# Last layer's final combine: the residual of the second token block moved into the PSUM accumulation of the last expert's placed rows

A Trainium2 kernel in raw Bass, reviewed for correctness before it was run.

## The reference

~~~python
import math
import jax, jax.numpy as jnp
from jax import lax
import numpy as np
D_MODEL = 1024
BATCH = 1
SEQ = 256
DEPTH = 2
GRID_W = 64
CTX_LEN = 256
EPS = 1e-6
N_MOD = 6
HEAD_DIM = 64
N_Q_HEADS = 8
N_KV_HEADS = 2
Q_PER_KV = N_Q_HEADS // N_KV_HEADS
WINDOW = 128
ATTN_BLOCK = 128
BAND = 3 * ATTN_BLOCK
ROPE_BASE = 10000.0
FNET_GROUPS = 4
FNET_GROUP_DIM = 128
FNET_WIDTH = FNET_GROUPS * FNET_GROUP_DIM
HYENA_WIDTH = 512
HYENA_ORDER = 2
SHORT_CONV = 3
FILTER_EMB = 33
FILTER_BANDS = (FILTER_EMB - 1) // 2
FILTER_HIDDEN = 64
DECAY_TARGET = 1e-2
FAST_DECAY_PCT = 0.3
SLOW_DECAY_PCT = 1.5
ATTN_WIDTH = N_Q_HEADS * HEAD_DIM
KV_WIDTH = N_KV_HEADS * HEAD_DIM
N_BRANCHES = 3
Q_OFF = 0
K_OFF = Q_OFF + ATTN_WIDTH
V_OFF = K_OFF + KV_WIDTH
F_OFF = V_OFF + KV_WIDTH
H_OFF = F_OFF + FNET_WIDTH
G_OFF = H_OFF + (HYENA_ORDER + 1) * HYENA_WIDTH
IN_WIDTH = G_OFF + N_BRANCHES * D_MODEL
N_EXPERTS = 16
N_GROUPS = 4
EXPERTS_PER_GROUP = N_EXPERTS // N_GROUPS
TOP_K = 2
EXPERT_FF = 1024
EXPERT_BLOCK = 128
kernel_name = 'hybrid_gated_attn_fnet_hyena_moe_dit'
def rms_norm(x, g):
    xf = x.astype(jnp.float32)
    y = xf * lax.rsqrt(jnp.mean(xf * xf, axis=-1, keepdims=True) + EPS)
    return (y * g.astype(jnp.float32)).astype(x.dtype)
def modulate(h, shift, scale):
    return h * (1 + scale) + shift
def axial_rope(x, rows, cols):
    n_freq = HEAD_DIM // 4
    freqs = ROPE_BASE ** (-jnp.arange(n_freq, dtype=jnp.float32) / n_freq)
    def rotate(xa, pos):
        ang = pos.astype(jnp.float32)[:, None] * freqs
        cos = jnp.cos(ang)[None, :, None, :]
        sin = jnp.sin(ang)[None, :, None, :]
        x1, x2 = xa[..., :n_freq], xa[..., n_freq:]
        return jnp.concatenate([x1 * cos - x2 * sin, x1 * sin + x2 * cos], axis=-1)
    half = HEAD_DIM // 2
    out = jnp.concatenate([rotate(x[..., :half], rows), rotate(x[..., half:], cols)], axis=-1)
    return out.astype(x.dtype)
def banded_attention(q, k, v, kc, vc, sink):
    bsz, n = q.shape[:2]
    nb = n // ATTN_BLOCK
    scale = HEAD_DIM ** -0.5
    qb = q.reshape(bsz, nb, ATTN_BLOCK, N_KV_HEADS, Q_PER_KV, HEAD_DIM)
    pad = ((0, 0), (ATTN_BLOCK, ATTN_BLOCK), (0, 0), (0, 0))
    def band(t):
        tb = jnp.pad(t, pad).reshape(bsz, nb + 2, ATTN_BLOCK, N_KV_HEADS, HEAD_DIM)
        return jnp.concatenate([tb[:, :-2], tb[:, 1:-1], tb[:, 2:]], axis=2)
    kb, vb = band(k), band(v)
    s_band = jnp.einsum('bnqhgd,bnkhd->bnhgqk', qb, kb).astype(jnp.float32) * scale
    qpos = jnp.arange(n, dtype=jnp.int32).reshape(nb, ATTN_BLOCK)
    kpos = (jnp.arange(nb, dtype=jnp.int32)[:, None] - 1) * ATTN_BLOCK + jnp.arange(BAND, dtype=jnp.int32)[None, :]
    kp = kpos[:, None, :]
    valid = (kp >= 0) & (kp < n) & (jnp.abs(kp - qpos[:, :, None]) <= WINDOW)
    s_band = jnp.where(valid[None, :, None, None], s_band, jnp.finfo(jnp.float32).min)
    s_ctx = jnp.einsum('bnqhgd,bchd->bnhgqc', qb, kc).astype(jnp.float32) * scale
    s_sink = jnp.broadcast_to(sink.astype(jnp.float32).reshape(1, 1, N_KV_HEADS, Q_PER_KV, 1, 1),
                              s_band.shape[:-1] + (1,))
    p = jax.nn.softmax(jnp.concatenate([s_band, s_ctx, s_sink], axis=-1), axis=-1)
    n_ctx = kc.shape[1]
    p_band = p[..., :BAND].astype(v.dtype)
    p_ctx = p[..., BAND:BAND + n_ctx].astype(v.dtype)
    o = jnp.einsum('bnhgqk,bnkhd->bnqhgd', p_band, vb) + jnp.einsum('bnhgqc,bchd->bnqhgd', p_ctx, vc)
    return o.reshape(bsz, n, ATTN_WIDTH)
def context_attention(q, kc, vc, sink):
    bsz, n = q.shape[:2]
    scale = HEAD_DIM ** -0.5
    qg = q.reshape(bsz, n, N_KV_HEADS, Q_PER_KV, HEAD_DIM)
    s = jnp.einsum('bqhgd,bkhd->bhgqk', qg, kc).astype(jnp.float32) * scale
    s_sink = jnp.broadcast_to(sink.astype(jnp.float32).reshape(1, N_KV_HEADS, Q_PER_KV, 1, 1), s.shape[:-1] + (1,))
    p = jax.nn.softmax(jnp.concatenate([s, s_sink], axis=-1), axis=-1)[..., :-1]
    o = jnp.einsum('bhgqk,bkhd->bqhgd', p.astype(vc.dtype), vc)
    return o.reshape(bsz, n, ATTN_WIDTH)
def fourier_mix(u):
    bsz, n, _ = u.shape
    ug = u.astype(jnp.float32).reshape(bsz, n, FNET_GROUPS, FNET_GROUP_DIM)
    y = jnp.fft.fft2(ug, axes=(1, 3), norm='ortho').real
    return y.reshape(bsz, n, FNET_WIDTH).astype(u.dtype)
def short_conv(u, w, b):
    up = jnp.pad(u, ((0, 0), (1, 1), (0, 0)))
    return up[:, :-2] * w[0] + up[:, 1:-1] * w[1] + up[:, 2:] * w[2] + b
def hyena_filters(n, w1, b1, freq, w2, b2, w3):
    pos = jnp.arange(n, dtype=jnp.float32)
    t = pos / max(n - 1, 1)
    omega = 2.0 * math.pi * pos / n
    bands = jnp.linspace(1e-4, FILTER_BANDS - 1, FILTER_BANDS, dtype=jnp.float32)
    feats = jnp.concatenate([t[:, None], jnp.cos(omega[:, None] * bands), -jnp.sin(omega[:, None] * bands)], axis=-1)
    h = jnp.sin(freq * (feats @ w1 + b1))
    h = jnp.sin(freq * (h @ w2 + b2))
    h = (h @ w3).reshape(n, HYENA_ORDER, 2, HYENA_WIDTH)
    deltas = jnp.abs(jnp.linspace(math.log(DECAY_TARGET) / SLOW_DECAY_PCT, math.log(DECAY_TARGET) / FAST_DECAY_PCT,
                                  HYENA_WIDTH, dtype=jnp.float32))
    h = h * jnp.exp(-t[:, None] * deltas)[:, None, None, :]
    fwd, bwd = h[:, :, 0], h[:, :, 1]
    k = jnp.concatenate([fwd, jnp.zeros_like(fwd[:1]), bwd[:0:-1]], axis=0)
    return k / jnp.sum(jnp.abs(k), axis=0, keepdims=True)
def fft_long_conv(u, k):
    n = u.shape[1]
    uf = jnp.fft.rfft(u, n=2 * n, axis=1)
    kf = jnp.fft.rfft(k, n=2 * n, axis=0)
    return jnp.fft.irfft(uf * kf[None], n=2 * n, axis=1)[:, :n]
def hyena_mix(u, conv_w, conv_b, filt, hyena_bias):
    n = u.shape[1]
    z = short_conv(u, conv_w, conv_b).astype(jnp.float32)
    v, x1, x2 = jnp.split(z, HYENA_ORDER + 1, axis=-1)
    k = hyena_filters(n, *filt)
    bias = hyena_bias.astype(jnp.float32)
    y = v
    for o, gate in enumerate((x1, x2)):
        y = gate * (fft_long_conv(y, k[:, o]) + y * bias[o])
    return y.astype(u.dtype)
def mix_tokens(p, kc, vc, pos, sink, conv_w, conv_b, filt, hyena_bias, w_ba, w_bf, w_bh, w_out):
    bsz, n, _ = p.shape
    q = p[..., Q_OFF:K_OFF].reshape(bsz, n, N_Q_HEADS, HEAD_DIM)
    if pos is None:
        ya = context_attention(q, kc, vc, sink)
    else:
        rows, cols = pos
        k = p[..., K_OFF:V_OFF].reshape(bsz, n, N_KV_HEADS, HEAD_DIM)
        v = p[..., V_OFF:F_OFF].reshape(bsz, n, N_KV_HEADS, HEAD_DIM)
        ya = banded_attention(axial_rope(q, rows, cols), axial_rope(k, rows, cols), v, kc, vc, sink)
    yf = fourier_mix(p[..., F_OFF:H_OFF])
    yh = hyena_mix(p[..., H_OFF:G_OFF], conv_w, conv_b, filt, hyena_bias)
    ga, gf, gh = jnp.split(jax.nn.sigmoid(p[..., G_OFF:]), N_BRANCHES, axis=-1)
    merged = ga * (ya @ w_ba) + gf * (yf @ w_bf) + gh * (yh @ w_bh)
    return merged @ w_out
def moe_ffn(h, w_router, b_router, w_gate, w_up, w_down):
    shape = h.shape
    tok = h.reshape(-1, D_MODEL)
    n_tok = tok.shape[0]
    aff = jax.nn.sigmoid((tok @ w_router).astype(jnp.float32))
    biased = (aff + b_router.astype(jnp.float32)).reshape(n_tok, N_GROUPS, EXPERTS_PER_GROUP)
    group_score = lax.top_k(biased, TOP_K)[0].sum(axis=-1)
    g_sel = jnp.argmax(group_score, axis=-1).astype(jnp.int32)
    in_group = jnp.take_along_axis(biased, g_sel[:, None, None], axis=1)[:, 0]
    e_idx = g_sel[:, None] * EXPERTS_PER_GROUP + lax.top_k(in_group, TOP_K)[1]
    w_sel = jnp.take_along_axis(aff, e_idx, axis=1)
    w_sel = w_sel / jnp.sum(w_sel, axis=-1, keepdims=True)
    n_asg = n_tok * TOP_K
    flat_e = e_idx.reshape(-1)
    flat_tok = jnp.repeat(jnp.arange(n_tok, dtype=jnp.int32), TOP_K)
    order = jnp.argsort(flat_e)
    se = flat_e[order]
    counts = jnp.bincount(flat_e, length=N_EXPERTS)
    padded = (counts + EXPERT_BLOCK - 1) // EXPERT_BLOCK * EXPERT_BLOCK
    pad_end = jnp.cumsum(padded)
    pad_start = pad_end - padded
    start = jnp.cumsum(counts) - counts
    dest = pad_start[se] + jnp.arange(n_asg, dtype=jnp.int32) - start[se]
    n_rows = -(-n_asg // EXPERT_BLOCK) * EXPERT_BLOCK + N_EXPERTS * EXPERT_BLOCK
    n_blk = n_rows // EXPERT_BLOCK
    row_tok = jnp.full((n_rows,), n_tok, jnp.int32).at[dest].set(flat_tok[order])
    row_w = jnp.zeros((n_rows,), jnp.float32).at[dest].set(w_sel.reshape(-1)[order])
    blk_expert = jnp.minimum(
        jnp.searchsorted(pad_end, jnp.arange(n_blk, dtype=pad_end.dtype) * EXPERT_BLOCK, side='right'),
        N_EXPERTS - 1)
    tok_pad = jnp.concatenate([tok, jnp.zeros((1, D_MODEL), tok.dtype)], axis=0)
    xs = tok_pad[row_tok].reshape(n_blk, EXPERT_BLOCK, D_MODEL)
    def expert_block(args):
        xb, e = args
        hb = jax.nn.silu(xb @ w_gate[e]) * (xb @ w_up[e])
        return hb @ w_down[e]
    ys = lax.map(expert_block, (xs, blk_expert)).reshape(n_rows, D_MODEL)
    out = jnp.zeros((n_tok + 1, D_MODEL), ys.dtype).at[row_tok].add(ys * row_w[:, None].astype(ys.dtype))
    return out[:n_tok].reshape(shape)
def setup_inputs(seed: int = 0) -> dict:
    key = jax.random.key(seed)
    ks = jax.random.split(key, 32)
    D = D_MODEL
    L = DEPTH
    def nrm(k, shape, scale):
        return scale * jax.random.normal(k, shape, jnp.float32)
    return {
        'x': nrm(ks[0], (BATCH, SEQ, D), 1.0),
        'c': nrm(ks[1], (BATCH, D), 1.0),
        'ctx': nrm(ks[2], (BATCH, CTX_LEN, D), 1.0),
        'c_ctx': nrm(ks[3], (D,), 1.0),
        'w_mod': nrm(ks[4], (L, D, N_MOD * D), 0.5 * D ** -0.5),
        'b_mod': nrm(ks[5], (L, N_MOD * D), 0.02),
        'norm_mix': 1.0 + nrm(ks[6], (L, D), 0.02),
        'norm_ffn': 1.0 + nrm(ks[7], (L, D), 0.02),
        'w_in': nrm(ks[8], (L, D, IN_WIDTH), D ** -0.5),
        'attn_sink': nrm(ks[9], (L, N_Q_HEADS), 0.5),
        'conv_w': nrm(ks[10], (L, SHORT_CONV, (HYENA_ORDER + 1) * HYENA_WIDTH), SHORT_CONV ** -0.5),
        'conv_b': nrm(ks[11], (L, (HYENA_ORDER + 1) * HYENA_WIDTH), 0.02),
        'filt_w1': nrm(ks[12], (L, FILTER_EMB, FILTER_HIDDEN), FILTER_EMB ** -0.5),
        'filt_b1': nrm(ks[13], (L, FILTER_HIDDEN), 0.02),
        'filt_freq': 1.0 + nrm(ks[14], (L, FILTER_HIDDEN), 0.02),
        'filt_w2': nrm(ks[15], (L, FILTER_HIDDEN, FILTER_HIDDEN), FILTER_HIDDEN ** -0.5),
        'filt_b2': nrm(ks[16], (L, FILTER_HIDDEN), 0.02),
        'filt_w3': nrm(ks[17], (L, FILTER_HIDDEN, HYENA_ORDER * 2 * HYENA_WIDTH), FILTER_HIDDEN ** -0.5),
        'hyena_bias': nrm(ks[18], (L, HYENA_ORDER, HYENA_WIDTH), 0.5),
        'w_branch_attn': nrm(ks[19], (L, ATTN_WIDTH, D), ATTN_WIDTH ** -0.5),
        'w_branch_fnet': nrm(ks[20], (L, FNET_WIDTH, D), FNET_WIDTH ** -0.5),
        'w_branch_hyena': nrm(ks[21], (L, HYENA_WIDTH, D), HYENA_WIDTH ** -0.5),
        'w_out': nrm(ks[22], (L, D, D), D ** -0.5),
        'w_router': nrm(ks[23], (D, N_EXPERTS), D ** -0.5),
        'b_router': nrm(ks[24], (N_EXPERTS,), 0.01),
        'w_exp_gate': nrm(ks[25], (L, N_EXPERTS, D, EXPERT_FF), D ** -0.5),
        'w_exp_up': nrm(ks[26], (L, N_EXPERTS, D, EXPERT_FF), D ** -0.5),
        'w_exp_down': nrm(ks[27], (L, N_EXPERTS, EXPERT_FF, D), EXPERT_FF ** -0.5),
        'norm_final': 1.0 + nrm(ks[28], (D,), 0.02),
    }
def reference(x, c, ctx, c_ctx, w_mod, b_mod, norm_mix, norm_ffn, w_in, attn_sink, conv_w, conv_b,
              filt_w1, filt_b1, filt_freq, filt_w2, filt_b2, filt_w3, hyena_bias,
              w_branch_attn, w_branch_fnet, w_branch_hyena, w_out,
              w_router, b_router, w_exp_gate, w_exp_up, w_exp_down, norm_final):
    bsz, n_lat, _ = x.shape
    n_ctx = ctx.shape[1]
    ROWS = n_lat // GRID_W
    rows = jnp.repeat(jnp.arange(ROWS, dtype=jnp.int32), GRID_W)
    cols = jnp.tile(jnp.arange(GRID_W, dtype=jnp.int32), ROWS)
    xl, xc = x, ctx
    silu_c = jax.nn.silu(c)
    silu_cc = jax.nn.silu(c_ctx)
    for l in range(DEPTH):
        last = l == DEPTH - 1
        mod_l = jnp.split(silu_c @ w_mod[l] + b_mod[l], N_MOD, axis=-1)
        mod_c = jnp.split(silu_cc @ w_mod[l] + b_mod[l], N_MOD, axis=-1)
        sh1, sc1, g1, sh2, sc2, g2 = [m[:, None, :] for m in mod_l]
        csh1, csc1, cg1, csh2, csc2, cg2 = mod_c
        filt = (filt_w1[l], filt_b1[l], filt_freq[l], filt_w2[l], filt_b2[l], filt_w3[l])
        mixer_weights = (attn_sink[l], conv_w[l], conv_b[l], filt, hyena_bias[l],
                         w_branch_attn[l], w_branch_fnet[l], w_branch_hyena[l], w_out[l])
        hl = modulate(rms_norm(xl, norm_mix[l]), sh1, sc1)
        hc = modulate(rms_norm(xc, norm_mix[l]), csh1, csc1)
        if last:
            kv_c = hc @ w_in[l][:, K_OFF:F_OFF]
        else:
            pc = hc @ w_in[l]
            kv_c = pc[..., K_OFF:F_OFF]
        kc = kv_c[..., :KV_WIDTH].reshape(bsz, n_ctx, N_KV_HEADS, HEAD_DIM)
        vc = kv_c[..., KV_WIDTH:].reshape(bsz, n_ctx, N_KV_HEADS, HEAD_DIM)
        pl = hl @ w_in[l]
        xl = xl + g1 * mix_tokens(pl, kc, vc, (rows, cols), *mixer_weights)
        if not last:
            xc = xc + cg1 * mix_tokens(pc, kc, vc, None, *mixer_weights)
        experts = (w_exp_gate[l], w_exp_up[l], w_exp_down[l])
        h2l = modulate(rms_norm(xl, norm_ffn[l]), sh2, sc2)
        xl = xl + g2 * moe_ffn(h2l, w_router, b_router, *experts)
        if not last:
            h2c = modulate(rms_norm(xc, norm_ffn[l]), csh2, csc2)
            xc = xc + cg2 * moe_ffn(h2c, w_router, b_router, *experts)
    return rms_norm(xl, norm_final)
_drawn_inputs = setup_inputs
def setup_inputs(seed=0):
    import zlib
    import numpy as np
    out = dict(_drawn_inputs(seed))
    spreads = {}
    factors = {'norm_mix': 2.902,
     'attn_sink': 64.0,
     'conv_b': 8.0,
     'filt_b1': 8.0,
     'filt_freq': 8.0,
     'filt_b2': 5.009,
     'norm_final': 7.356}
    for name, (base, spread) in spreads.items():
        noise = np.random.default_rng([zlib.crc32(name.encode()), seed]).standard_normal(out[name].shape)
        drawn = base * np.exp(spread * noise) if base else spread * noise
        out[name] = __import__('jax').numpy.asarray(drawn.astype(out[name].dtype))
    for name, factor in factors.items():
        out[name] = (out[name] * factor).astype(out[name].dtype)
    return out
~~~

## The kernel before

This version passed the check below.

Parts that the change does not touch are left out, as marked.

~~~python
from contextlib import ExitStack
import numpy as np
import concourse.bass as bass
from concourse import mybir
F32 = mybir.dt.float32
F32R = mybir.dt.float32r
I32 = mybir.dt.int32
ALU = mybir.AluOpType
ACT = mybir.ActivationFunctionType
AX = mybir.AxisListType
P = 128
D = 1024
KB = D // P
SEQ = 256
DEPTH = 2
HD = 64
NH = 8
NKV = 2
NE = 16
EPS = 1e-6
HY = 512
CH = 512
SLOT = KB * CH
HALF = SLOT // 2
N_RAW, N_SPLIT = 6, 3
N_BANK = 7
MOD_BANK = 7
EARLY_BANK = 5
UNIT = 4 * CH
PER_EXPERT = 12
PER_LAYER = PER_EXPERT * NE
W_OFF = {"q": 0, "kv": 512, "f": 768, "v": 1280, "x1": 1792, "x2": 2304, "ga": 2816, "gf": 3840, "gh": 4864}
ROWS_PER_PART = 64
FREQ = SEQ // 2 + 1
OVER_BLOCKS = [3, 1]
MAGIC = 12582912.0
TWO_PI = (6.28125, 0.0019350051879882812, 3.019915981956753e-07)
INV_2PI = 0.15915494309189535
PI = 3.1415925
HALF_ROWS = P + 2
C_ID, C_TRI, C_ONE = 0, 128, 256
C_DFT = 384
C_INV = C_DFT + 2 * 6 * P
C_ROPE = C_INV + 4 * SEQ
C_MASK = C_ROPE + 2 * 4 * HD
C_EXP = C_MASK + 2 * 512
C_END = C_EXP + 64
K_ID, K_TRI, K_ONE = 0, 128, 256
K_DFT = 384
K_HY = K_DFT + 2 * 4 * P
K_ROPE = K_HY + 2 * 4 * P
K_MASK = K_ROPE + 2 * 4 * HD
K_EXP = K_MASK + 2 * 512
K_END = K_EXP + 64
# ... lines 55 to 61 left out
GOT_EARLY = [1, 3]
GOT_LATE = [2, 3]
def first_chunk(l):
    T = tokens_of(l)
# ... lines 66 to 82 left out
def plan_jobs(l):
    T = tokens_of(l)
    S = list(range(len(T) // 2))
# ... lines 86 to 170 left out
FILTER_STEPS = 8
GROUPS = [(l, part) for l in range(DEPTH) for part in range(3)]
SCALE_ROWS = [(2, 3), (), (0, 1)]
BIAS_LOADS = [4 + len(SCALE_ROWS[part]) for _, part in GROUPS]
UNITS_BEFORE = [0, KB, 5 * KB, 6 * KB]
SUMS = [{(1, "g", 2): 2, (2, "g", 2): 3, (2, "b", 4): 4}, {(2, "g", 5): 5}]
RIDES = (1, 4, 7, 10, 13, 16, 18)
def unit_buffer(u):
    return 0 if u < 2 * KB else (u - (2 * KB if u < 5 * KB else 5 * KB)) % 3
UNITS_IN = [[u for u in range(KB, 6 * KB) if unit_buffer(u) == i] for i in range(3)]
ADD_AT = [{(0, "first", 0): 16, (0, "first", 1): 17, (0, "b", 1): 18, (0, "b", 3): 19, (0, "pre", 0): 20, (0, "taken", 0): 21,
# ... lines 182 to 187 left out
VECTORS = {2: 2, 3: 2, 4: 1, 5: 1}
ADDED = {}
for _u in range(2 * KB, 6 * KB):
    ADDED[_u] = ADDED.get(_u - 1, 0) + VECTORS[_u // KB]
OPENING = [("filter", 0, 0), ("filter", 0, 1), ("unit", 0), ("filter", 0, 2), ("unit", 1), ("unit", 2), ("filter", 0, 3),
           ("unit", 3), ("unit", 4), ("filter", 0, 4), ("unit", 5), ("filter", 0, 6), ("unit", 6), ("unit", 7),
           ("group", 0), ("filter", 0, 5), ("filter", 0, 7)]
def mirrored_constants():
# ... lines 196 to 221 left out
    const[:, K_EXP:K_END] = np.tile(np.arange(NE), 4)[None]
# ... lines 223 to 225 left out
def hybrid_kernel(nc, A, out):
# ... lines 227 to 236 left out
    DONE = {n: i + 1 for i, n in enumerate(order)}
    TAKEN, seen = {}, {"act": 0, "dve": 0}
    for n in order:
        seen[taker[n]] += 1
        TAKEN[n] = seen[taker[n]]
    def w_in(l, name, n, cols):
        o = W_OFF[name] + n * CH
        return A["w_in"][l, :, o:o + cols].rearrange("(k p) n -> p k n", p=P)
# ... lines 245 to 270 left out
    SPLIT = [(key, last) for key, _, last in mix if key[0] in ("in", "g", "b", "o")]
    SPLIT_NO = {key: i for i, (key, _) in enumerate(SPLIT)}
    ctx = ExitStack()
    with ctx:
        def sb(name, shape, dt=F32):
            return ctx.enter_context(nc.sbuf_tensor(name, shape, dt))
        def sem(name):
            return ctx.enter_context(nc.semaphore(name))
        bank = [ctx.enter_context(nc.psum_tensor(f"bank{i}", [P, 512], F32)) for i in range(8)]
# ... lines 280 to 300 left out
        M = 3 * SLOT
# ... lines 302 to 339 left out
        PT = work[:, 3120:5168].rearrange("p (i g k n) -> p i g k n", i=2, g=2, k=4)
# ... lines 341 to 419 left out
        spec_dram = nc.dram_tensor("spec_dram", (DEPTH, P, 2 * 4 * HY), F32, kind="Internal").ap()
        x_dram = nc.dram_tensor("x_dram", (P * 2, D), F32, kind="Internal").ap()
        mod_dram = nc.dram_tensor("mod_dram", (DEPTH, 2, 6, D), F32, kind="Internal").ap()
        hp_dram = nc.dram_tensor("hp_dram", (DEPTH * 2, 2 * HALF_ROWS, 3 * HY), F32, kind="Internal").ap()
        ys_dram = nc.dram_tensor("ys_dram", (P * NE, D), F32, kind="Internal").ap()
        ys_over = [nc.dram_tensor(f"ys_over{l}", (P * NE * OVER_BLOCKS[l], D), F32, kind="Internal").ap()
                   for l in range(DEPTH)]
        h2_of = [nc.dram_tensor(f"h2_dram{l}", (P * len(tokens_of(l)), D), F32, kind="Internal").ap() for l in range(DEPTH)]
        row_tok_of = [nc.dram_tensor(f"row_tok{l}", (P * ROWS_PER_PART, 1), I32, kind="Internal").ap()
# ... lines 429 to 532 left out
        T_BEFORE = [0, 4]
        SQUARES = [0, 4, 8, 12, 14]
        ROOTS = [0, 1, 5, 7, 9]
        ROWS_AT = {(0, 0): 0, (0, 1): 4, (1, 0): 8, (1, 1): 12}
        N_SMALL = 16 * 4
# ... lines 538 to 550 left out
        def expert_w(l, name, e, n):
# ... lines 552 to 554 left out
            return w[l, bass.ds(e, 1), :, n * CH:(n + 1) * CH].rearrange("o (k p) n -> p (o k) n", p=P)
        def slot(s, cols=CH):
            return ring[:, s * SLOT:s * SLOT + KB * cols].rearrange("p (k n) -> p k n", k=KB)
        def quarter_w(l, name, e, q):
# ... lines 559 to 575 left out
        EXPERT_CHUNKS = (("w_exp_gate", 0), ("w_exp_up", 0), ("w_exp_gate", 1), ("w_exp_up", 1),
                         ("w_exp_down", 0), ("w_exp_down", 1))
        EXPERT_W = ("w_exp_gate", "w_exp_up", "w_exp_down")
# ... lines 579 to 732 left out
        def _(pool):
# ... lines 734 to 800 left out
            for l in range(DEPTH):
                T = tokens_of(l)
# ... lines 803 to 880 left out
                if l + 1 == DEPTH:
                    nc.gpsimd.memset(ys[:, 1, :], 0.0).then_inc(zero_rows, 1)
                    pool.wait_ge(zero_rows, 1)
                    pool.dma_start(ys_rows[:, NE - 1, :], ys[:, 1, :]).then_inc(zero_rows_stored, 16)
                for e in range(2, NE + 2 if l + 1 < DEPTH else NE + 1):
                    if e < NE:
# ... lines 887 to 895 left out
                    pool.wait_ge(ys_took, 2 * (Lb + e - 1))
                    pool.dma_start(ys_rows[:, e - 2, :], ys[:, e % 2, :]).then_inc(ys_stored[e % 2], 16)
                o = over[l]
                def gather_end(done):
# ... lines 900 to 923 left out
                with pool.If(busiest > P):
# ... lines 925 to 928 left out
                    with pool.Fori(0, OVER_BLOCKS[l]) as b:
                        with pool.Fori(0, NE) as e:
# ... lines 931 to 935 left out
                            pool.indirect_dma_start(xs[:, 0, :], None, h2_of[l][:, :],
                                                    bass.IndirectOffsetOnAxis(ap=idx_over[:, 0:1], axis=0))\
                                .then_inc(o["xs"], 16)
                            pool.wait_ge(o["ys"], k + 1)
                            pool.wait_ge(o["pace"], k * 2 + 2)
                            nc.gpsimd.tensor_tensor(pace, pace, pace, ALU.subtract).then_inc(o["pace"], 1)
# ... lines 942 to 947 left out
                def gather_outputs(tbs, done, v):
                    for tb in tbs:
                        k = T.index(tb)
                        for i2, got in ((0, got_a), (1, got_b)):
                            pool.indirect_dma_start(got[:, k, :], None, ys_dram[:, :],
                                                    bass.IndirectOffsetOnAxis(ap=idx_tok[:, i2, tb:tb + 1], axis=0),
                                                    bounds_check=P * NE - 1, oob_is_err=False).then_inc(got_loaded[k], 16)
                    with pool.If(busiest > P):
                        for tb in tbs:
# ... lines 957 to 970 left out
                if l + 1 < DEPTH:
# ... lines 972 to 978 left out
                    for tb in range(2):
                        pool.wait_ge(combined, tb + 1)
                        pool.dma_start(x_dram[tb * P:(tb + 1) * P, :], x[:, tb, :]).then_inc(x_stored[tb], 16)
                    store_spectra(l + 1)
# ... lines 983 to 987 left out
        def _(act):
# ... lines 989 to 1017 left out
            def split_high(key):
                c = SPLIT_NO[key]
                s, v = slot_at[key]
                for q in range(4):
# ... lines 1022 to 1024 left out
                    elif key[0] == "o" and key[2] == 1:
                        T = tokens_of(key[1])
# ... lines 1027 to 1032 left out
                    cols, n = quarter(key, q)
                    nc.scalar.activation(high_of(key, q)[:, 0:n], ring[:, cols], ACT.Copy).then_inc(split_hi, 1)
                    yield
            def high_parts(l, tb, half, name, out_sem):
# ... lines 1037 to 1081 left out
            for l in range(DEPTH):
                T = tokens_of(l)
# ... lines 1084 to 1091 left out
                def late_square(tb):
                    act.wait_ge(combined, T_BEFORE[l - 1] + tb + 1)
                    square_of(2 * l, tb, tb, got_a[:, tb, :])
                hstage = hstages[l]
# ... lines 1096 to 1196 left out
                S = len(T) // 2
# ... lines 1198 to 1360 left out
                if l + 1 < DEPTH:
# ... lines 1362 to 1367 left out
                    filter_step(l + 1, 5)
                    squares(2 * (l + 1), range(2), lambda k: act.wait_ge(combined, T_BEFORE[l] + k + 1))
                    root(2 * (l + 1), 0, 2)
                    filter_step(l + 1, 7)
            nc.scalar.activation(c_raw[:, 1, 0:1], c_raw[:, 1, 0:1], ACT.Sqrt)
            for k in range(2):
                act.wait_ge(combined, T_BEFORE[1] + k + 1)
                square_of(4, k, k, hrow[:, k, :])
                root(4, k, 1, k)
        @block.vector
        def _(dve):
# ... lines 1379 to 1456 left out
            def tap_norm(l, o):
                b = take(("fn", l, o))
                nc.vector.reciprocal(rcol[l][:, o, :], b[:, 0:4]).then_inc(dve_took, 1)
                dve.wait_ge(dve_took, took[0])
                TT(norm_at[l][o], ident.unsqueeze(1).broadcast_to([P, 4, P]),
                   rcol[l][:, o, :].unsqueeze(2).broadcast_to([P, 4, P]), ALU.mult).then_inc(norm_spread, 1)
            def modulated(row, k, tb):
# ... lines 1464 to 1484 left out
            def inverse_rms(ph, at, nt, n=0):
                cols = slice(at, at + nt)
                s0, s1, s2, s3, s4 = (stat[:, i, cols] for i in range(5))
                dve.wait_ge(squared, SQUARES[ph] + at + nt)
                nc.vector.tensor_scalar(s1, s0, 1.0 / D, EPS, ALU.mult, ALU.add).then_inc(var_ready, 1)
# ... lines 1490 to 1495 left out
            def split_low(key):
                for q in range(4):
                    dve.wait_ge(split_hi, 4 * SPLIT_NO[key] + q + 1)
                    cols, n = quarter(key, q)
                    TT(m_lo[:, cols], ring[:, cols], high_of(key, q)[:, 0:n].bitcast(F32), ALU.subtract).then_inc(split_lo, 1)
                    yield
            def first_rows(low):
# ... lines 1503 to 1535 left out
            def first_norm(l, low=()):
                ph = 2 * l
                dve.wait_ge(ab_loaded, 32 * (ph + 1))
                T = tokens_of(l)
# ... lines 1540 to 1553 left out
            def late_norm(l, low):
                inverse_rms(2 * l, 2, 2, 1)
                for tb in late_rows(l):
                    next(low)
                    dve.wait_ge(mm_done, DONE[("hT", l, 0, tb - 2, 1)])
                    modulated(hrow[:, tb % 2, :], tb, tb)
            def add_last(l, k, tb):
                for n in range(2):
                    dve.wait_ge(last_placed, 2 * k + n + 1)
                    xt = x[:, tb, n * CH:(n + 1) * CH]
                    TT(xt, xt, bank[4 + 2 * k + n][:, :], ALU.add).then_inc(last_added, 1)
                dve.wait_ge(last_added, 2 * k + 2)
            def combine_last(l, k, tb):
                dve.wait_ge(got_loaded[k], 32 * (l + 1))
                link(nc.vector.scalar_tensor_tensor(out=x[:, tb, :], in0=end_a[:, k, :], scalar=w_tok[:, 0, k:k + 1],
                                                    in1=x[:, tb, :], op0=ALU.mult, op1=ALU.add))
                nc.vector.scalar_tensor_tensor(out=x[:, tb, :], in0=end_b[:, k, :], scalar=w_tok[:, 1, k:k + 1],
                                               in1=x[:, tb, :], op0=ALU.mult, op1=ALU.add).then_inc(combined, 1)
                dve.wait_ge(combined, T_BEFORE[l] + k + 1)
            def combine(l, k, tb):
                dve.wait_ge(g_loaded, 16 * (2 * l + 2))
# ... lines 1575 to 1577 left out
                ga, gb = got_a[:, k, :], got_b[:, k, :]
                link(nc.vector.scalar_tensor_tensor(out=gb, in0=gb, scalar=w_tok[:, 1, k:k + 1], in1=ga,
                                                    op0=ALU.mult, op1=ALU.add))
                link(TT(gb, gb, G_bc[:, tb // 2, :], ALU.mult))
                TT(x[:, tb, :], x[:, tb, :], gb, ALU.add).then_inc(combined, 1)
                dve.wait_ge(combined, T_BEFORE[l] + k + 1)
            def rotate(row, tb, nh, j):
                w = nh * HD
# ... lines 1586 to 1602 left out
            for l in range(DEPTH):
                T = tokens_of(l)
# ... lines 1605 to 1736 left out
                S = nt // 2
# ... lines 1738 to 1783 left out
                for br in range(3):
                    for i in range(2):
                        add_unit(l, br, "first", i)
                    for q, _ in enumerate(split_low(("g", l, br, 1)) if br else ()):
                        if l == 0 and q == 2:
                            modulation(br + 1)
# ... lines 1790 to 1794 left out
                    add_unit(l, br, "low", 0)
                    for q, _ in enumerate(split_low(("b", l, br))):
                        add_unit(l, br, "b", q)
                    for i in range(2):
# ... lines 1799 to 1840 left out
                dve.wait_ge(x_loaded, (64, 80)[l])
                for k, tb in enumerate(T):
                    for n in range(2):
                        b = take(("o", l, n, tb))
# ... lines 1845 to 1931 left out
                def shares():
# ... lines 1933 to 1940 left out
                    link(TT(r(14), r(14), r(10), ALU.mult))
                    link(nc.vector.tensor_reduce(w_tok[:, 0, 0:nt], r16(13), AX.X, ALU.add))
                    link(nc.vector.tensor_reduce(w_tok[:, 1, 0:nt], r16(14), AX.X, ALU.add))
                    yield
                    if l + 1 == DEPTH:
# ... lines 1946 to 1972 left out
                def take_ys(e, par):
# ... lines 1974 to 1978 left out
                    for n in range(2):
                        gated(ys[:, par, n * CH:(n + 1) * CH], n, down_at(e)).then_inc(ys_took, 1)
                def hidden(e):
                    dve.wait_ge(silu_done, e * 2 + (2 * Lb + 2))
# ... lines 1983 to 1987 left out
                def low_of(bk, hi, lo, half, par, made, out_sem, v):
                    dve.wait_ge(made, v)
                    part = slice(4 * half, 4 * half + 4)
                    TT(lo[:, par, part, :], bk[:, :].rearrange("p (k n) -> p k n", k=4),
                       hi[:, par, part, :].bitcast(F32), ALU.subtract).then_inc(out_sem, 1)
# ... lines 1993 to 2026 left out
                    expert(i * 2, 0)
                    expert(i * 2 + 1, 1)
                expert(NE - 2, 0)
                expert(NE - 1, 1)
                take_ys(NE - 2, 0)
                low(NE, 10)
                low(NE, 11)
                if l + 1 < DEPTH:
                    filter_step(l + 1, 0)
                    filter_step(l + 1, 1)
                o = over[l]
                dve.wait_ge(dve_took, TAKEN[("tot", l)])
                busiest = dve.value_load(most[0:1, 0:1], min_val=0, max_val=512)
                take_ys(NE - 1, 1)
                with dve.If(busiest > P):
                    dve.wait_ge(ys_stored[0], 8 * (Lb + NE))
                    with dve.Fori(0, OVER_BLOCKS[l] * NE) as k:
                        dve.wait_ge(o["s"], k + 1)
                        for n in range(2):
                            t = TT(hexp[:, n, :], bank[3 + 2 * n][:, :], silu[:, n, :], ALU.mult)
                        t.then_inc(o["h"], 1)
                        dve.wait_ge(o["d"], k + 1)
                        for n in range(2):
                            t = gated(ys[:, 0, n * CH:(n + 1) * CH], n)
                        t.then_inc(o["ys"], 1)
                    if l + 1 == DEPTH:
                        dve.wait_ge(got_ready, GOT_EARLY[l])
                if l + 1 < DEPTH:
                    low = split_low(("in", l + 1, "v"))
                    made = taps(l + 1, 0)
                    for _ in low:
                        next(made)
                    for _ in made:
                        pass
                    filter_step(l + 1, 3)
                    filter_step(l + 1, 4)
                    for k in range(2):
                        combine(l, k, T[k])
                    filter_step(l + 1, 5)
                    filter_step(l + 1, 6)
                    inverse_rms(2 * (l + 1), 0, 2)
                    dve.wait_ge(ab_loaded, 32 * (2 * (l + 1) + 1))
                    modulated(hrow[:, 0, :], 0, 0)
                    filter_step(l + 1, 7)
                else:
                    for k, tb in enumerate(T):
                        add_last(l, k, tb)
                    for k, tb in enumerate(T):
                        combine_last(l, k, tb)
            dve.wait_ge(final_loaded, 16)
            for tb in range(2):
                inverse_rms(4, tb, 1, tb)
                nc.vector.scalar_tensor_tensor(out=final_rows[:, tb, :], in0=x[:, tb, :], scalar=stat[:, 3, tb:tb + 1],
                                               in1=final_w, op0=ALU.mult, op1=ALU.mult).then_inc(final_ready, 1)
        @block.tensor
        def _(pe):
            at = [0]
            def begin(*name):
                i = at[0]
                assert order[i] == name, (order[i], name)
                if i >= N_BANK:
                    old = order[i - N_BANK]
                    pe.wait_ge(act_took if taker[old] == "act" else dve_took, TAKEN[old])
                at[0] += 1
                return bank[i % N_BANK]
            def mm(o, a, b, first, last):
                return nc.tensor.matmul(o, a, b, start=first, stop=last)
            def keep_busy(b, n):
                for _ in range(n):
                    mm(b[:, 0:2 * P], ident, dft[:, 0, 0:2, :].rearrange("p b m -> p (b m)"), True, True)
            def turn(dst, src, n):
                for j in range(n):
                    ins = nc.tensor.transpose(dst[:, j * P:(j + 1) * P], src[:, j * P:(j + 1) * P], ident)
                return ins
            unit = [0]
            def modulation():
                u = unit[0]
                unit[0] += 1
                g, k = u // KB, u % KB
                src, loaded, v = unit_at(u)
                if u == 0:
                    pe.wait_ge(c_ready, 1)
                if k == 0 and g:
                    pe.wait_ge(mod_made, g)
                pe.wait_ge(loaded, v)
                for j in range(4):
                    ins = nc.tensor.matmul(bank[MOD_BANK][32 * j:32 * (j + 1), :],
                                           c_act[:, k, :], src[:, j * CH:(j + 1) * CH], start=k == 0, stop=k == KB - 1,
                                           tile_position=(0, 32 * j))
                ins.then_inc(unit_used, 1)
            def sum_units(g):
                pe.wait_ge(mod_made, g)
                pe.wait_ge(unit_added, ADDED[KB * g + KB - 1])
                n = len(unit_sums[g])
                for i, part in enumerate(unit_sums[g]):
                    by = picks[i] if n > 1 else ones[:, 0:2]
                    for j in range(4):
# ... lines 2124 to 2129 left out
            def taps(l, o):
                pe.wait_ge(hid_ready, l + 1)
                pe.wait_ge(taps_loaded[l], 48)
                for sign in (1, 0):
                    for tt in range(2):
                        b = begin("f3", l, o, sign, tt)
                        mm(b[:, :], hid[l][:, 3 - sign, tt * P:(tt + 1) * P], w3[l][:, o, :], True, True).then_inc(mm_done, 1)
            def tap_norm(l, o):
                pe.wait_ge(abs_ready, 4 * l + 2 * o + 2)
# ... lines 2139 to 2143 left out
            def tap_spectra(l, o):
                for k, (blk, sign) in enumerate(((FR0, 0), (FR1, 0), (FI0, 1), (FI1, 1))):
                    if k == spread_at(l):
                        pe.wait_ge(norm_spread, 2 * l + o + 1)
                        b = begin("fr", l, o)
                        mm(b[:, :], ones, norm_at[l][o].rearrange("p j n -> p (j n)"), True, True).then_inc(mm_done, 1)
                    b = begin("fk", l, o, k)
                    for tt in range(2):
                        ins = mm(b[:, :], dft[:, tt, blk, :], filt_pm[l][o][:, sign, tt, :], tt == 0, tt == 1)
                    ins.then_inc(mm_done, 1)
            def filter_step(l, g):
                if g == 0:
                    pe.wait_ge(filt_loaded[l], 64)
                    b = begin("fl", l, 1)
                    if l:
                        b = bank[EARLY_BANK]
                    mm(b[0:64, 0:SEQ], w1[l], feats[l], True, True).then_inc(mm_done, 1)
                elif g == 1:
                    pe.wait_ge(sin_out, 2 * l + 1)
                    b = begin("fl", l, 2)
                    if l:
                        b = bank[EARLY_BANK - 1]
                    mm(b[:, 0:SEQ], w2[l], hid[l][0:64, 2, :], True, True).then_inc(mm_done, 1)
                elif g in (2, 3):
                    taps(l, g - 2)
# ... lines 2169 to 2175 left out
            b = begin("fc")
            mm(b[:, 0:3 * DEPTH], frows.rearrange("p h n -> p (h n)"), frow_id, True, True).then_inc(mm_done, 1)
            for kind, *what in OPENING:
                if kind == "unit":
# ... lines 2180 to 2183 left out
            for l in range(DEPTH):
                T = tokens_of(l)
# ... lines 2186 to 2198 left out
                def part_products(b, lo, tb, key, q, last):
                    hi = high_of(key, q)
                    cols, n = quarter(key, q)
                    c = n // 2
                    for k in range(2):
                        kk = 2 * q + k
                        th, tl = hT_hi[:, kk, tb * P:(tb + 1) * P], lo[:, tb, kk, :]
                        wh = hi[:, k * c:(k + 1) * c]
                        wl = m_lo[:, cols.start + k * c:cols.start + (k + 1) * c]
                        mm(b[:, 0:c], th, wh, kk == 0, False)
                        mm(b[:, 0:c], th, wl, False, False)
                        ins = mm(b[:, 0:c], tl, wh, False, kk == KB - 1)
                    if q == 3:
                        ins.then_inc(mm_done, 1)
                    elif last:
                        ins.then_inc(split_used, 1)
                def project(key, names, tbs, lo=hT_lo, ready=None, behind_first=()):
                    n0 = 4 * SPLIT_NO[key]
                    if ready is None:
                        banks = []
                        for q in range(4):
                            pe.wait_ge(split_lo, n0 + q + 1)
                            for k, tb in enumerate(tbs):
                                if q == 0:
                                    banks.append(begin(*names[k]))
# ... lines 2224 to 2267 left out
                for s in range(nt // 2):
                    for g in range(5):
# ... lines 2270 to 2277 left out
                        if g > 0:
                            pe.wait_ge(act_took, TAKEN[("fp", l, s, g - 1)])
                            b = begin("fy", l, s, g - 1)
                            cos, sin = pq[:, (g - 1) % 2, 0:FREQ], pq[:, (g - 1) % 2, FREQ:2 * FREQ]
                            mm(b[:, 0:P], four_d[:, 0:P], cos[:, 0:P], True, False)
                            mm(b[:, 0:P], four_d[:, P:2 * P], sin[:, 0:P], False, True)
                            mm(b[:, P:SEQ], four_d[:, 0:P], cos[:, 1:FREQ], True, False)
                            mm(b[:, P:SEQ], four_d[:, 2 * P:3 * P], sin[:, 1:FREQ], False, True)\
                                .then_inc(mm_done, 1)
                    if (l, s) == (0, 0):
# ... lines 2288 to 2291 left out
                for i in range(len(pairs) + 3):
                    if i < len(pairs):
                        tb, j = pairs[i]
                        keys = slice(0, 512) if tb < 2 else slice(256, 512)
                        both = [begin("sc", l, tb, j, g) for g in range(NKV)]
                        for g, b in enumerate(both):
                            rows = slice(g * HD, (g + 1) * HD)
                            mm(b[:, 0:keys.stop - keys.start], qT[rows, j, tb * P:(tb + 1) * P], kT[rows, keys],
                               True, True).then_inc(mm_done, 1)
                    if l == 0 and i in RIDES:
                        modulation()
# ... lines 2303 to 2308 left out
                    if i >= 3:
# ... lines 2310 to 2312 left out
                        b = begin("pv", l, tb, j)
                        for n, k in enumerate(kb):
                            for g in range(NKV):
                                at_d = g * HD
# ... lines 2317 to 2321 left out
                def spectrum(o, s):
                    for blk in (FR0, FI0, FR1, FI1):
# ... lines 2324 to 2328 left out
                        if o and blk == FI0:
                            pe.wait_ge(y_ready, 2 * T_BEFORE[l] + 2 * (s + 1))
                        mm(b[:, :], to_freq[:, blk, :], z[:, 2 * s + blk // 2, 0, :], True, True).then_inc(mm_done, 1)
                def halves(o, s):
                    for odd in (1, 0):
# ... lines 2334 to 2358 left out
                for br in range(3):
# ... lines 2360 to 2364 left out
                    for n in range(2):
                        banks = []
                        for q in range(4):
                            pe.wait_ge(split_lo, 4 * SPLIT_NO[("b", l, br)] + q + 1)
                            cols, _ = quarter(("b", l, br), q)
                            wh = m_hi[:, q, n * CH:(n + 1) * CH]
                            wl = m_lo[:, cols.start + n * CH:cols.start + (n + 1) * CH]
                            for k, tb in enumerate(T):
                                if q == 0:
                                    banks.append(begin("b", l, br, n, tb))
                                b = banks[k]
                                th, tl = (t[:, q, tb * P:(tb + 1) * P] for t in (branch_hi, branch_lo[br]))
                                mm(b[:, :], th, wh, q == 0, False)
                                mm(b[:, :], th, wl, False, False)
                                ins = mm(b[:, :], tl, wh, False, q == 3)
                                if q == 3:
                                    ins.then_inc(mm_done, 1)
                            if q < 3 and n == 1:
                                ins.then_inc(split_used, 1)
                            ride(l, br, "b", 4 * n + q)
                for k, tb in enumerate(T):
                    pe.wait_ge(merged_ready, 2 * T_BEFORE[l] + nt + k + 1)
                    for half in range(2):
# ... lines 2388 to 2410 left out
                b = begin("slots", l)
                mm(b[:, 0:P], ones, tri, True, True).then_inc(mm_done, 1)
                b = begin("cnt", l)
                keep_busy(b, 12 if nt == 4 else 10)
# ... lines 2415 to 2454 left out
                def product(bk, hi, lo, e, p, par):
                    pe.wait_ge(lo_done, ready_at(e, p) + Wb)
                    i = position(e, p) % N_SPLIT
                    for k in range(2):
                        kk = 2 * (p % 4) + k
                        first = p % 4 == 0 and k == 0
                        for n in range(2):
                            cols = slice(k * D + n * CH, k * D + (n + 1) * CH)
                            mm(bk[n][:, :], hi[:, par, kk, :], w_hi[:, i, cols], first, False)
                            mm(bk[n][:, :], hi[:, par, kk, :], w_lo[:, i, cols], False, False)
                        for n in range(2):
                            cols = slice(k * D + n * CH, k * D + (n + 1) * CH)
                            ins = mm(bk[n][:, :], lo[:, par, kk, :], w_hi[:, i, cols], False, p % 4 == 3 and k == 1)
                    ins.then_inc(w_used, 1)
                def gate_up(e, par):
# ... lines 2470 to 2506 left out
                gate_up(0, 0)
                def expert(e, par, last=False):
                    gate_up(e, par)
                    down(e - 1, 1 - par, 0)
# ... lines 2511 to 2514 left out
                        filter_step(l + 1, 0)
                    down(e - 1, 1 - par, 1)
                expert(1, 1)
                with pe.Fori(0, NE // 2 - 2) as i:
                    expert(i * 2 + 2, 0)
                    expert(i * 2 + 3, 1)
                expert(NE - 2, 0)
                expert(NE - 1, 1, last=True)
                down(NE - 1, 1, 0)
                down(NE - 1, 1, 1)
                if l + 1 < DEPTH:
                    filter_step(l + 1, 1)
                o = over[l]
                pe.wait_ge(dve_took, TAKEN[("tot", l)])
                busiest = pe.value_load(most[0:1, 0:1], min_val=0, max_val=512)
                if l + 1 < DEPTH:
                    pe.wait_ge(ys_took, 2 * (Lb + NE))
                with pe.If(busiest > P):
                    if l + 1 == DEPTH:
                        pe.wait_ge(ys_took, 2 * (Lb + NE))
                    with pe.Fori(0, OVER_BLOCKS[l] * NE) as k:
                        pe.wait_ge(o["xs"], k * 16 + 16)
                        for half in range(2):
                            t = turn(bank[2 + half], xs[:, 0, half * 512:(half + 1) * 512], 4)
                        t.then_inc(o["xt"], 1)
                        pe.wait_ge(o["xe"], k + 1)
                        pe.wait_ge(o["w"], k * 96 + 96)
                        for c in range(4):
                            for kk in range(KB):
                                t = mm(bank[2 + c][:, :], over_xT[:, kk, :], slot(c)[:, kk, :], kk == 0, kk == KB - 1)
                        t.then_inc(o["gu"], 1)
                        pe.wait_ge(o["h"], k + 1)
                        for half in range(2):
                            t = turn(bank[6 + half], hexp[:, half, :], 4)
                        t.then_inc(o["ht"], 1)
                        pe.wait_ge(o["he"], k + 1)
                        for n in range(2):
                            for kk in range(KB):
                                t = mm(bank[n][:, :], over_hT[:, kk, :], slot(4 + n)[:, kk, :], kk == 0, kk == KB - 1)
                        t.then_inc(o["d"], 1)
                    pe.wait_ge(o["ys"], OVER_BLOCKS[l] * NE)
                if l + 1 < DEPTH:
                    for g in range(2, FILTER_STEPS):
                        filter_step(l + 1, g)
                else:
                    for k in range(nt):
                        for n in range(2):
                            pe.wait_ge(ys_took, 2 * (Lb + NE) - 1 + n)
                            mm(bank[4 + 2 * k + n][:, :], last_turned[:, k, :], ys[:, 1, n * CH:(n + 1) * CH], True, True)\
                                .then_inc(last_placed, 1)
_INS = ['x', 'c', 'ctx', 'c_ctx', 'w_mod', 'b_mod', 'norm_mix', 'norm_ffn', 'w_in', 'attn_sink', 'conv_w', 'conv_b',
        'filt_w1', 'filt_b1', 'filt_freq', 'filt_w2', 'filt_b2', 'filt_w3', 'hyena_bias', 'w_branch_attn',
        'w_branch_fnet', 'w_branch_hyena', 'w_out', 'w_router', 'b_router', 'w_exp_gate', 'w_exp_up', 'w_exp_down',
        'norm_final']
def _constants():
    import math
    import numpy as np
    f32 = np.float32
    p = np.arange(128)
    const = np.zeros((128, C_END), f32)
    const[:, C_ID:C_ID + 128] = np.eye(128)
    const[:, C_TRI:C_TRI + 128] = p[:, None] < p[None, :]
    const[:, C_ONE:C_ONE + 128] = 1.0
    t = np.arange(256)
    f = np.arange(256)
    ang = 2 * np.pi * (np.outer(t, f) % 512) / 512
    cos, msin, alt = np.cos(ang), -np.sin(ang), (-1.0) ** t
    dft = np.zeros((256, 6, 128))
    dft[:, 0], dft[:, 1] = cos[:, :128], cos[:, 128:]
    dft[:, 2], dft[:, 3] = msin[:, :128], msin[:, 128:]
    dft[:, 4] = dft[:, 2]
    dft[:, 4, 0] = 0.0
    dft[:, 2, 0] = alt
    dft[:, 5] = dft[:, 0]
    dft[:, 5, 0] = alt
    const[:, C_DFT:C_INV] = dft.reshape(2, 128, 6 * 128).transpose(1, 0, 2).reshape(128, -1)
    inv = np.zeros((4, 128, 256))
    ci, si = 2 * cos.T / 512, 2 * msin.T / 512
    ci[0] /= 2
    si[0] = alt / 512
    inv[0], inv[1], inv[2], inv[3] = ci[:128], ci[128:], si[:128], si[128:]
    const[:, C_INV:C_ROPE] = inv.transpose(1, 0, 2).reshape(128, -1)
    freqs = (f32(10000.0) ** (-np.arange(16, dtype=f32) / f32(16))).astype(f32)
    rope = np.zeros((256, 4, 64))
    for half, pos in ((0, t // 64), (1, t % 64)):
        a = (pos.astype(f32)[:, None] * freqs).astype(f32).astype(np.float64)
        c = slice(32 * half, 32 * half + 32)
        rope[:, 2, c] = np.concatenate([np.cos(a), np.cos(a)], 1)
        rope[:, 3, c] = np.concatenate([-np.sin(a), np.sin(a)], 1)
    rope[:, 0:2] = rope[:, 2:4].astype(f32) * 0.125
    const[:, C_ROPE:C_MASK] = rope.reshape(2, 128, 256).transpose(1, 0, 2).reshape(128, -1)
    mask = np.zeros((256, 512))
    mask[:, :256] = np.where(np.abs(t[:, None] - t[None, :]) <= 128, 0.0, -1.0e30)
    const[:, C_MASK:C_EXP] = mask.reshape(2, 128, 512).transpose(1, 0, 2).reshape(128, -1)
    const[:, C_EXP:C_END] = np.tile(np.arange(16), 4)[None]
# ... lines 2610 to 2630 left out
def kernel(**inputs):
# ... lines 2632 to 2634 left out
    from concourse.bass_utils import run_bass_kernel_spmd as _run
    nc = _bacc.Bacc("TRN2", target_bir_lowering=False, num_devices=1)
    arrays, aps = {}, {}
    for name in _INS:
        a = _np.ascontiguousarray(inputs[name])
        arrays[f"in_{name}_dram"] = a
        aps[name] = nc.dram_tensor(f"in_{name}_dram", a.shape, _mybir.dt.from_np(a.dtype), kind="ExternalInput").ap()
    for name, a in _constants().items():
        arrays[f"in_{name}_dram"] = a
        aps[name] = nc.dram_tensor(f"in_{name}_dram", a.shape, _mybir.dt.from_np(a.dtype), kind="ExternalInput").ap()
    out = nc.dram_tensor("out_0_dram", (1, SEQ, D), _mybir.dt.float32, kind="ExternalOutput").ap()
# ... lines 2646 to 2649 left out
~~~

## The change

In the last layer, the tensor engine seeds banks 6 and 7 with the second token block's residual through an identity matmul while it would otherwise wait for the last expert's rows. The placing matmul then accumulates onto that seed. The vector engine can therefore read residual plus placed rows straight from PSUM as the addend of its first weighted add, so the separate additions for that block disappear. The first block keeps its old path, and the counts of `last_placed`, `last_added` and `combined` stay the same.

~~~diff
--- before.py
+++ after.py
@@ -2068,12 +2068,19 @@
                     dve.wait_ge(ab_loaded, 32 * (2 * (l + 1) + 1))
                     modulated(hrow[:, 0, :], 0, 0)
                     filter_step(l + 1, 7)
                 else:
-                    for k, tb in enumerate(T):
-                        add_last(l, k, tb)
-                    for k, tb in enumerate(T):
-                        combine_last(l, k, tb)
+                    add_last(l, 0, T[0])
+                    combine_last(l, 0, T[0])
+                    for n in range(2):
+                        dve.wait_ge(last_placed, 2 + n + 1)
+                        cols = slice(n * CH, (n + 1) * CH)
+                        nc.vector.scalar_tensor_tensor(out=x[:, T[1], cols], in0=end_a[:, 1, cols], scalar=w_tok[:, 0, 1:2],
+                                                       in1=bank[6 + n][:, :], op0=ALU.mult, op1=ALU.add).then_inc(last_added, 1)
+                    dve.wait_ge(last_added, 4)
+                    nc.vector.scalar_tensor_tensor(out=x[:, T[1], :], in0=end_b[:, 1, :], scalar=w_tok[:, 1, 1:2],
+                                                   in1=x[:, T[1], :], op0=ALU.mult, op1=ALU.add).then_inc(combined, 1)
+                    dve.wait_ge(combined, T_BEFORE[l] + 2)
             dve.wait_ge(final_loaded, 16)
             for tb in range(2):
                 inverse_rms(4, tb, 1, tb)
                 nc.vector.scalar_tensor_tensor(out=final_rows[:, tb, :], in0=x[:, tb, :], scalar=stat[:, 3, tb:tb + 1],
@@ -2556,12 +2563,14 @@
                 if l + 1 < DEPTH:
                     for g in range(2, FILTER_STEPS):
                         filter_step(l + 1, g)
                 else:
+                    for n in range(2):
+                        mm(bank[6 + n][:, :], ident, x[:, T[1], n * CH:(n + 1) * CH], True, False)
                     for k in range(nt):
                         for n in range(2):
                             pe.wait_ge(ys_took, 2 * (Lb + NE) - 1 + n)
-                            mm(bank[4 + 2 * k + n][:, :], last_turned[:, k, :], ys[:, 1, n * CH:(n + 1) * CH], True, True)\
+                            mm(bank[4 + 2 * k + n][:, :], last_turned[:, k, :], ys[:, 1, n * CH:(n + 1) * CH], k == 0, True)\
                                 .then_inc(last_placed, 1)
 _INS = ['x', 'c', 'ctx', 'c_ctx', 'w_mod', 'b_mod', 'norm_mix', 'norm_ffn', 'w_in', 'attn_sink', 'conv_w', 'conv_b',
         'filt_w1', 'filt_b1', 'filt_freq', 'filt_w2', 'filt_b2', 'filt_w3', 'hyena_bias', 'w_branch_attn',
         'w_branch_fnet', 'w_branch_hyena', 'w_out', 'w_router', 'b_router', 'w_exp_gate', 'w_exp_up', 'w_exp_down',
~~~

## The check

The check is the build for the chip, then a run in the instruction-level simulator with its race detector on. The run must end, and the outputs must be finite and agree with the reference within bounds. The ways it can end:

A. it passes
B. a data race: two accesses to the same memory (SBUF, PSUM or DRAM) that nothing orders, a PSUM bank conflict among them
C. a semaphore race: a wait that different increments can meet, or an increment or clear that is not ordered with a wait and can change what the wait sees
D. deadlock or hang: instructions wait on each other for ever, whether the build finds the cycle, the simulator stops, or the run times out
E. NaN or inf turns up in an output or on the way
F. wrong values: finite, but they differ from the reference by more than the check allows
G. a read of memory that was never written or still holds another tile's data, or an access out of bounds
H. the build refuses the kernel: no space, an operand or instruction that the hardware rules do not allow, or a check of the builder such as low-precision accumulation
I. the chip stops the program with an error

## The review, before the run

**Gathered rows `end_a` and `end_b` (least trusted).**
- In the old code both blocks went through `combine_last(l, k, tb)`. Its first line is `dve.wait_ge(got_loaded[k], 32 * (l + 1))`, so block 1 waited for `got_loaded[1]` to reach 64.
- The new code calls `combine_last(l, 0, T[0])`, which waits only for `got_loaded[0]`. The inlined block 1 then reads `end_a[:, 1, cols]` and `end_b[:, 1, :]`. Its only waits are `last_placed` at 3 and 4, then `last_added` at 4.
- These rows are filled by Pool's gathers. The body of `gather_end` is not shown. However, `gather_outputs` counts each block on its own semaphore with `.then_inc(got_loaded[k], 16)`, twice per layer, which matches the old wait of 32 per layer.

Substitute orderings for block 1:
- `got_loaded[0] >= 64` covers only block 0's two gathers. The Trainium skill's page "DMA: Bandwidth & Descriptors" says that sharing a queue does not order completion, so here a full count on block 0's semaphore says nothing about block 1's gathers.
- `last_placed` comes from PE, which waits on `ys_took`. That semaphore is raised by the vector engine itself, so no gather is behind it.
- `last_added` and `combined` are vector increments.
- `dve.wait_ge(got_ready, GOT_EARLY[l])` stands inside `dve.If(busiest > P)`. It runs only when an expert has more than 128 tokens. With 256 tokens and two choices over 16 experts the mean is 32, so that branch is unlikely.

On the ordinary path nothing visible orders the DMA writes of `end_a[:, 1, :]` and `end_b[:, 1, :]` before the vector reads. Even if the data usually lands in time, a race detector has no edge between the two.

**Banks 6 and 7.** The identity matmuls now run before the `ys_took` wait.
- The overflow path puts the hidden transposes in `bank[6 + half]`. If the ordinary path does the same, `down(NE - 1, ...)` must already have waited for both halves to be read, which frees the banks.
- The danger would be `down_at(NE - 1)` naming bank 6, since `take_ys` would still be reading it. That definition is hidden. The old choice of banks 4 to 7 for placing suggests that the down outputs sit lower. This is a second, smaller suspicion of the same kind.

**Accumulation.** The seed uses start True, stop False. For k = 1, `k == 0` is False, so the placing matmul adds onto the seed. Each bank holds one full-width group, and the k = 0 matmuls go to banks 4 and 5, so no start flag clears the seed. Safe.

**`x` read by PE.** Layer 1's attention residual is written long before. Norm, router and expert products depend on it, so PE's earlier waits carry the order. The vector write of `x[:, T[1], cols]` waits for `last_placed` 3 or 4, and PE completes both seed reads before those increments. Safe.

**Counts.**
- `last_placed` goes 1, 2 for block 0 and 3, 4 for block 1; the waits `2 + n + 1` are 3 and 4.
- `last_added` reaches 2 in `add_last`, then 4.
- `combined` reaches `T_BEFORE[1] + 2` = 6, which the scalar engine expects for k = 1. No deadlock and no ambiguous wait.

**Operands.** `scalar_tensor_tensor` takes one PSUM input and one SBUF input, which is allowed. `ident` already serves `turn`, so fp32 against `x` should build. `w_tok[:, 0, 1:2]` is the same scalar as before. The second add waits for `last_added` 4 before it reads `x`.

**Numerics.** The identity product preserves `x` to fp32 accuracy, and only the order of the sums changes. The result would be right if the gathered rows had arrived. Stale rows would give wrong values or NaN, but the unordered access itself is reported first.

Chances: A 7%, B 85%, C 1%, D 1%, E 1%, F 2%, G 2%, H 1%, I 0%.

Forecast: B

## The result

The version failed with a data race.

~~~text
RaceCondition: Single-core race (core 0)
READ(ring) without proper synchronization with prior op WRITE(ring) that updates got_loaded1 to 48, but this READ only waited on got_loaded1 >= 32. The prior op is SDMA packets on SWDGE queue 0 (qPoolDynamic) engines 0,1,2,3,4,5,6,7,8,9,10,11,12,13,14,15 (#239 on engine 0).
Prior Instruction I-1370 :  PL DMACopy out=[dt.float32@ring_set+1024:[[24576, 128], [1, 1024]]] in=[dt.float32@ys_dram_set:[[1024, 2048], [1, 1024]], dt.int32@idx_tok_set+1:[[8, 128], [1, 1]], R[Pool_val_2047_1368]] queue=qPoolDynamic mode=Copy oob_is_err=False cce_op=AluOpType.bypass single_packet=False ant_dge_precooked=False  update:S[got_loaded1]+=16
Current Instruction I-6668 : DVE TensorScalarPtr wait:S[last_placed]>=3 out=[dt.float32@x_set+1024:[[4096, 128], [1, 512]]] in=[dt.float32@ring_set+1024:[[24576, 128], [1, 512]], dt.float32@w_tok_set+1:[[8, 128], [1, 1]], dt.float32@bank6_set:[[512, 128], [1, 512]]] op0=AluOpType.mult reverse0=False op1=AluOpType.add reverse1=False apply_transpose=False is_tensor_scalar_addr=False is_scalar_tensor_tensor=True is_tensor_tensor_scan=False negate_second_output=False  update:S[last_added]++1
~~~

## The repair

A later version passed the same check. Against the failing version:

~~~diff
--- before.py
+++ after.py
@@ -2065,18 +2065,19 @@
                     filter_step(l + 1, 5)
                     filter_step(l + 1, 6)
                     inverse_rms(2 * (l + 1), 0, 2)
                     dve.wait_ge(ab_loaded, 32 * (2 * (l + 1) + 1))
                     modulated(hrow[:, 0, :], 0, 0)
                     filter_step(l + 1, 7)
                 else:
                     add_last(l, 0, T[0])
                     combine_last(l, 0, T[0])
+                    dve.wait_ge(got_loaded[1], 32 * (l + 1))
                     for n in range(2):
                         dve.wait_ge(last_placed, 2 + n + 1)
                         cols = slice(n * CH, (n + 1) * CH)
                         nc.vector.scalar_tensor_tensor(out=x[:, T[1], cols], in0=end_a[:, 1, cols], scalar=w_tok[:, 0, 1:2],
                                                        in1=bank[6 + n][:, :], op0=ALU.mult, op1=ALU.add).then_inc(last_added, 1)
                     dve.wait_ge(last_added, 4)
                     nc.vector.scalar_tensor_tensor(out=x[:, T[1], :], in0=end_b[:, 1, :], scalar=w_tok[:, 1, 1:2],
                                                    in1=x[:, T[1], :], op0=ALU.mult, op1=ALU.add).then_inc(combined, 1)
                     dve.wait_ge(combined, T_BEFORE[l] + 2)
~~~

## Why

**The fault.** The old last-layer path ran `combine_last(l, k, tb)` for both blocks. Its first line is `dve.wait_ge(got_loaded[k], 32 * (l + 1))`, so block 1 waited for `got_loaded[1]` to reach 64 before reading its gathered rows.

The changed code keeps the helper only for block 0, as `combine_last(l, 0, T[0])`. Block 1 is written out by hand, and the arithmetic was copied without that wait. The new loop waits only on `last_placed`, and the final add only on `last_added`. Both then read rows that Pool's gathers fill: `end_a[:, 1, cols]` and `end_b[:, 1, :]`.

**The count.** Each block has two gathers per layer, 16 increments each.
- Layer 0 brings `got_loaded[1]` to 32.
- Layer 1's first gather brings it to 48, its second to 64.

The message names the first of these: a Pool `DMACopy` into `ring_set+1024`, 1024 columns, indexed from `idx_tok_set+1`, which "updates got_loaded1 to 48". The reader is the vector instruction with `wait:S[last_placed]>=3`, with inputs `ring_set+1024` (512 columns), `w_tok_set+1` and `bank6_set`. That is the `n = 0` trip of the new loop, since `2 + n + 1` is 3 and `bank[6 + n]` is bank 6.

The detector credits the vector engine with `got_loaded1 >= 32` only. This equals layer 0's total, so it is most likely left from layer 0's combine, some of whose lines are left out above. 32 does not cover 48.

**Why no other wait covers it.**
- `got_loaded[0]` counts block 0's gathers, not block 1's.
- `last_placed` is raised by the tensor engine, whose visible wait there, `ys_took`, is raised by the vector engine.
- `last_added` and `combined` are raised by the vector engine.
- The wait on `got_ready` stands inside `dve.If(busiest > P)`, so it gives no order when no expert overflows.

**The repair.** One added line does the work: `dve.wait_ge(got_loaded[1], 32 * (l + 1))`, placed before the loop. With `l` equal to 1 the threshold is 64, the full count of all four gathers on that semaphore.

It therefore covers the `end_a` read that was reported and the `end_b` read after the loop. The second read had the same missing edge against the gather that goes to 64, but the one report printed does not show it.

This cures the fault. The vector engine now holds until the data has landed, and the wait is the one the change had dropped.

**What plays no part.** `add_last(l, 0, T[0])` and `combine_last(l, 0, T[0])` are untouched. The tensor engine's side is unchanged in the repair: the identity seed into banks 6 and 7, and `k == 0` as the start flag. The repaired version passes with them, so on the simulated run the early seeding of those banks is not a fault.

**Not settled.** The body of `gather_end` is left out, so the line that issued the reported copy is not shown; that it is a gather of block 1 is inferred from the operands. Whether the simulated run entered the overflow branch is not shown. No output values from the failing version are shown, so whether the early read would have changed them is unknown.

## On a chip

Yes, it could do harm: the vector engine may read a block-1 row before the gather has landed and take whatever that part of `ring` held, which could give wrong output without any error. The Trainium skill's page "DMA: Bandwidth & Descriptors" says that once the full increment of a DMA's completion semaphore has arrived, its data has landed; the code shown has no such wait for block 1 and no other order on the ordinary path. How often the timing would expose it was not run.

## The review in hindsight

The review was right, in cause and in letter. The deciding step was to open the helper that block 1 no longer calls and note that its "first line is `dve.wait_ge(got_loaded[k], 32 * (l + 1))`". It then tested the remaining waits as possible substitutes, most of them by asking who raises the semaphore and the one on `got_ready` by its place inside a branch. The tool's message matches that account for the `end_a` read.

One point stayed looser than it needed to be. The review did not work out what the vector engine could already know about `got_loaded[1]`. Two gathers of 16 per layer give 32 after layer 0, and 48 and 64 in layer 1. That comparison of 32 against 48 is the one the detector printed.

The second suspicion, that the early seeding of banks 6 and 7 meets `take_ys`, was kept small. The repaired version passes with the seeding in place.

## What to carry to other kernels

When a helper call is replaced by code written out in place, list every wait inside the helper as well as its arithmetic, and find each one again on the new path. For each buffer filled by a DMA, name the semaphore that this DMA raises and check that the reader waits for its full count, or for a signal of an engine that has waited for it; the semaphore of a sibling transfer issued earlier is no substitute. Compare the cumulative count after the transfer, and after every other DMA that can be in flight on the same semaphore, with the highest value the reading engine has waited for: a wait met in an earlier layer does not cover a later one.
